# A change to a kernel

A Trainium2 kernel in Tile. Each change is traced through the code before it is run; then its result is given, and at the end why.

## The inputs

From the reference program:

~~~python
D_MODEL = 1024
BATCH = 1
SEQ = 1024
DEPTH = 2
CTX_LEN = 256
GRID_W = 64
D_MIX = D_MODEL
D_SSD = D_MIX // 2
SSD_HEAD_DIM = 64
SSD_HEADS = D_SSD // SSD_HEAD_DIM
SSD_GROUPS = 2
SSD_HPG = SSD_HEADS // SSD_GROUPS
SSD_STATE = 128
SSD_CONV = 3
SSD_CHUNK = 128
D_S5 = D_MIX - D_SSD
S5_CH = 16
S5_GROUPS = D_S5 // S5_CH
S5_STATE = 64
FFN_CONV = 3
D_FF = 2816
XBC_DIM = D_SSD + 2 * SSD_GROUPS * SSD_STATE
D_PROJ = D_SSD + XBC_DIM + 2 * SSD_HEADS + D_S5
NORM_EPS = 1e-6
kernel_name = 'hybrid_bidir_ssd_s5_flow_block'
~~~

The reference program's inputs, by name, type and shape:

~~~text
x: float32 [1, 1024, 1024]
c: float32 [1, 1024]
ctx: float32 [1, 256, 1024]
c_ctx: float32 [1024]
w_ada: float32 [2, 1024, 6144]
b_ada: float32 [2, 6144]
g_pre_mix: float32 [2, 1024]
g_post_mix: float32 [2, 1024]
g_pre_ffn: float32 [2, 1024]
g_post_ffn: float32 [2, 1024]
w_in: float32 [2, 1024, 2064]
ssd_conv_w: float32 [2, 3, 1024]
ssd_conv_b: float32 [2, 1024]
ssd_dt_bias: float32 [2, 2, 8]
ssd_a_log: float32 [2, 2, 8]
ssd_d: float32 [2, 8]
ssd_norm_g: float32 [2, 512]
s5_a_re: float32 [2, 2, 32, 64]
s5_a_im: float32 [2, 2, 32, 64]
s5_log_dt: float32 [2, 2, 32]
s5_b_re: float32 [2, 32, 64, 16]
s5_b_im: float32 [2, 32, 64, 16]
s5_c_re: float32 [2, 32, 16, 64]
s5_c_im: float32 [2, 32, 16, 64]
s5_d: float32 [2, 512]
s5_glu_w: float32 [2, 512, 512]
s5_glu_b: float32 [2, 512]
w_out: float32 [2, 1024, 1024]
ffn_w_up: float32 [2, 1024, 5632]
ffn_conv_w: float32 [2, 3, 5632]
ffn_conv_b: float32 [2, 5632]
ffn_w_down: float32 [2, 2816, 1024]
~~~

## The kernel

This version passes the check below. Parts that the changes do not touch are left out, as marked.

~~~python
import itertools
import math
from contextlib import ExitStack
import concourse.bass as bass
import concourse.tile as tile
from concourse import mybir
from concourse._compat import with_exitstack
F32 = mybir.dt.float32
F32R = mybir.dt.float32r
I32 = mybir.dt.int32
AF = mybir.ActivationFunctionType
OP = mybir.AluOpType
AX = mybir.AxisListType
P = 128
D = 1024
KT = D // P
SEQ = 1024
CTX = 256
TOK = SEQ + CTX
DEPTH = 2
NCH = TOK // P
NG = 32
GP = 16
# ... lines 24 to 27 left out
CA = TOK // 8 + GAP
# ... lines 29 to 34 left out
def dap(t, offset, dims):
    return bass.AP(tensor=t.tensor, offset=t.offset + offset, ap=[list(d) for d in dims])
class Queue:
    def __init__(self, kern, eng):
        self.kern, self.eng, self.last = kern, eng, None
# ... lines 40 to 61 left out
class Stream:
    def __init__(self, gen, out):
        self.gen, self.out = gen, out
    def step(self):
        next(self.gen, None)
    def fill(self, n):
        while len(self.out) < n:
            self.step()
    def take(self):
        return self.out.pop(0)
class Kern:
    def __init__(self, ctx, tc, I, out):
        self.ctx, self.tc, self.nc, self.I, self.out = ctx, tc, tc.nc, I, out
        self.dff = I["ffn_w_down"].shape[1]
        self.pe, self.sp = Queue(self, tc.nc.tensor), Queue(self, tc.nc.sync)
        self.bg, self.fg, self.late, self.flags, self.fgn, self.ytb = [], [], [], set(), 1, 2
        self.hold = None
        self.pause = False
    def pools(self):
        tc, ctx = self.tc, self.ctx
        self.const = ctx.enter_context(tc.tile_pool(name="const", bufs=1))
        self.par = ctx.enter_context(tc.tile_pool(name="par", bufs=2))
        self.tiny = ctx.enter_context(tc.tile_pool(name="tiny", bufs=1))
        self.wp = ctx.enter_context(tc.tile_pool(name="wp", bufs=2))
        self.act = ctx.enter_context(tc.tile_pool(name="act", bufs=1))
        self.units, self.unit_of = list(range(33)), {}
        self.psm = ctx.enter_context(tc.tile_pool(name="psm", bufs=4, space=bass.MemoryType.PSUM))
        self.pss = ctx.enter_context(tc.tile_pool(name="pss", bufs=4, space=bass.MemoryType.PSUM))
        self.dram = ctx.enter_context(tc.tile_pool(name="dram", bufs=1, space=bass.MemoryType.DRAM))
    def pool(self, name, bufs=1, **kw):
        return self.tc.tile_pool(name=name, bufs=bufs, reuse_waits="tile", **kw)
    def tick(self, n=1):
        for _ in range(n):
            late, self.late = self.late, []
            for k, f in late:
                if k:
                    self.late.append((k - 1, f))
                else:
                    f()
            for _ in range(self.fgn):
                while self.fg and next(self.fg[0], StopIteration) is StopIteration:
                    self.fg.pop(0)
            while self.bg and not self.pause:
                it = self.bg.pop(0)
                if next(it, StopIteration) is not StopIteration:
                    self.bg.append(it)
                    break
# ... lines 109 to 118 left out
    def flag(self, name, it):
        self.flags.add(name)
        def run():
            yield from it
            self.flags.discard(name)
        return run()
    def psum(self, name="ps"):
        return self.pss.tile([P, 512], F32, name=name, tag="ps")
# ... lines 127 to 206 left out
    def s5_tables(self, l, pool, pa):
        nc, I = self.nc, self.I
        v = nc.vector
        lam = self.par.tile([P, 2, 3, 32], F32, name="lam", bufs=1)
        pw = pool.tile([P, 2, 9, 32], F32, name="pw")
# ... lines 212 to 214 left out
        if True:
            if True:
                rows = pa.tile([32, 4, P], F32, name="rows", tag="big", bufs=3)
# ... lines 218 to 227 left out
                step = pa.tile([32, 2], F32, name="step")
# ... lines 229 to 272 left out
                fr = pa.tile([P, 2, 32], F32, name="fr")
# ... lines 274 to 294 left out
        T = dict(lam=lam, wt=self.dram.tile([P, GP, 2, 2, P], F32, name=f"wt{l}"),
                 ct=self.dram.tile([P, NG, 3 * P], F32, name=f"ct{l}"))
        self.T[l] = T
# ... lines 298 to 303 left out
    def s5_tabw(self, l, T, par, pool, engs, G=2, nb=2, lag=0):
        nc = self.nc
        pw, nC, bb, dcol = par
        def put(w, e, d):
# ... lines 308 to 313 left out
                ws = pool.tile([P, 2, 2 * P], F32, name="ws", bufs=3 if lag else 1)
# ... lines 315 to 329 left out
    def s5_tabc(self, l, T, par, pool, engs, G=2, nb=2, lag=0):
        nc, v = self.nc, self.nc.vector
        pw, nC, bb, dcol = par
# ... lines 333 to 346 left out
        def put(cc, bd, q, d, e):
# ... lines 348 to 388 left out
        for _ in range(4 + 4 * lag):
# ... lines 390 to 393 left out
    def s5_inputs(self, T, X, ut, pool):
        nc = self.nc
        nxt = None
        for i in range(9):
            cur, nxt = nxt, []
            if i < 8:
# ... lines 400 to 402 left out
                for g in (2 * i, 2 * i + 1):
                    W = pool.tile([P, 2, 2, P], F32, name="tabW", bufs=3)
                    self.sp.dma_start(W, T["wt"][:, g])
                    nxt.append(W)
            if i:
                for q in range(2):
                    g = 2 * i - 2 + q
                    for d in range(2):
                        ps = self.psum()
                        pv = ps[:, :2 * CA].rearrange("p (j c) -> p j c", j=2)
# ... lines 413 to 431 left out
        t = pool.tile([P, 2, 4, n], F32, name="sp")
# ... lines 433 to 465 left out
    def s5_save(self, X, xh, d):
        tail = self.sp.tail
# ... lines 468 to 472 left out
    def s5_out(self, T, ut, xh, yd, pool, c0=0):
# ... lines 474 to 476 left out
        for q in range(GP + 2):
# ... lines 478 to 493 left out
            if q % 4 == 0:
                Y = pool.tile([P, 8, CA], F32, name="Y8")
            r = 2 * (q % 2)
            ps = self.psm.tile([P, 512], F32, name="mm")
            pv = ps[:, :2 * CA].rearrange("p (j c) -> p j c", j=2)
# ... lines 499 to 511 left out
    def params(self, l, q):
        nc, I, par = self.nc, self.I, self.par
        v = nc.vector
        pr = self.prs[l] = {}
        rows = par.tile([P, P], F32, name="rows", tag="rows", bufs=3)
        segs = [("b_ada", 48), ("g_pre_mix", 8), ("g_post_mix", 8), ("g_pre_ffn", 8), ("g_post_ffn", 8),
# ... lines 518 to 525 left out
        ps = self.psum()
# ... lines 527 to 531 left out
        nt = 2 * self.dff // P
        n = 2 * nt
        fc = par.tile([P, 4 * nt], F32, name="fcols")
        fr = [par.tile([P, P], F32, name="frows", tag="rows", bufs=3) for _ in range(2)]
# ... lines 536 to 556 left out
    def cond(self):
        nc, v = self.nc, self.nc.vector
        rows = self.wp.tile([16, P], F32, name="crows", tag="raw")
        self.sp.dma_start(rows[0:8], dap(self.I["c"], 0, [[P, 8], [1, P]]))
        self.sp.dma_start(rows[8:16], dap(self.I["c_ctx"], 0, [[P, 8], [1, P]]))
        ps = self.psum()
# ... lines 563 to 567 left out
    def ada(self, l, pr, blocks, n1, ahead, gap=0):
# ... lines 569 to 572 left out
        nb = len(blocks)
        todo = [(i, k) for i in range(nb) for k in range(0, KT, n1)]
        raws, ps = {}, None
        for n in range(len(todo) + ahead):
            if n < len(todo):
                i, k = todo[n]
                if n1 == 1:
                    raw = self.unit(512).unsqueeze(1)
                else:
                    raw = self.wp.tile([P, n1, 512], F32, name="adaw", bufs=1)
# ... lines 583 to 585 left out
            if n >= ahead:
                i, k0 = todo[n - ahead]
                raw = raws.pop(n - ahead)
# ... lines 589 to 601 left out
        ps = self.psum()
# ... lines 603 to 608 left out
    def modvec(self, pr, which, k0=0, k1=KT):
# ... lines 610 to 624 left out
    def split(self, src, nk, n=P, eng=None):
        nc = self.nc
        raw = self.wp.tile([P, KT * P], F32, name="raw")
        hi = self.wp.tile([P, KT * P], F32R, name="whi")
        lo = self.wp.tile([P, KT * P], F32R, name="wlo")
        m = nk * n
        self.sp.last = nc.sync.dma_start(raw[:, :m].rearrange("p (k n) -> p k n", n=n), src)
        nc.scalar.copy(hi[:, :m], raw[:, :m])
        (eng or nc.vector).tensor_tensor(lo[:, :m], raw[:, :m], hi[:, :m].bitcast(F32), op=OP.subtract)
        f = lambda t: t[:, :m].rearrange("p (k n) -> p k n", n=n)
        return f(hi), f(lo)
    def mm3(self, ps, w, a, sl, first=True, last=True):
        mm = self.nc.tensor.matmul
        whi, wlo = w
        for k, (ahi, alo) in enumerate(a):
            mm(ps, whi[:, k], ahi[:, sl], start=first and k == 0, stop=False)
            mm(ps, whi[:, k], alo[:, sl], start=False, stop=False)
            i = mm(ps, wlo[:, k], ahi[:, sl], start=False, stop=last and k == len(a) - 1)
        self.pe.last = i
    def unit(self, n, dt=F32):
        i = self.units.pop(0)
        u = self.unit_at(i, n)
        self.unit_of[u.tensor.name] = i
        return u if dt is F32 else u.bitcast(dt)
    def unit_at(self, i, n):
        return self.act.tile([P, UN], F32, name="unit", tag=f"unit{i}")[:, :n]
    def free(self, *ts):
        for t in ts:
            u = self.unit_of.pop(t.tensor.name, None)
            if u is not None:
                self.units.append(u)
    def stats(self, xs, n, pool, bufs=3):
        nc, v = self.nc, self.nc.vector
        tmp = lambda name: pool.tile([P, n], F32, name=name, tag="nt", bufs=bufs)
        acc = tmp("sq")
        for k, x in enumerate(xs):
            self.sqsum(acc, x, k == 0, tmp)
        yield
        yield from self.rms(acc, n, len(xs) * P)
        return acc
# ... lines 665 to 671 left out
    def rsums(self, acc, n, cnt):
        nt = n // P
        ps = self.psum()
# ... lines 675 to 679 left out
    def rms(self, acc, n, cnt):
        nt = n // P
        rs = self.rsums(acc, n, cnt)
        yield
        for j0 in range(0, nt, 4):
            m = min(4, nt - j0)
            ps = self.psum()
            for j in range(m):
                self.pe.matmul(ps[:, j * P:(j + 1) * P], rs[:, j0 + j:j0 + j + 1].to_broadcast([P, P]), self.ident,
                                 start=True, stop=True)
            self.nc.scalar.copy(acc[:, j0 * P:(j0 + m) * P], ps[:, :m * P])
    def segs(self, t0, n):
        c = max(0, min(CTX - t0, n))
        return [(slice(a, b), r) for a, b, r in ((0, c, 1), (c, n, 0)) if a < b]
    def prenorm(self, xs, blk, R, A, B, out, pool, eng=None):
        for k in range(KT):
            out.append(self.split_act(self.normed(xs, k, blk, R, A, B, pool), blk[1], eng))
            yield
    def normed(self, xs, k, blk, R, A, B, pool):
        t = pool.tile([P, blk[1]], F32, name="pn_t", tag="nt")
        self.affine(t, xs[k], k, blk, R, A, B)
        self.free(xs[k])
        return t
    def affine(self, t, x, k, blk, R, A, B):
        t0, n, _ = blk
        self.nc.vector.tensor_tensor(t, x, R, op=OP.mult)
        for sl, r in self.segs(t0, n):
            self.nc.scalar.activation(t[:, sl], t[:, sl], AF.Identity, bias=B[:, k, r:r + 1], scale=A[:, k, r:r + 1])
    def halves(self, src, n, out, pool):
        h = n // 2
        v, g = self.nc.vector, self.nc.gpsimd
        lo, hi = slice(0, h), slice(h, n)
        out += [[] for _ in range(7)]
        for k in range(KT // 2):
            b1, b2 = src(k), src(k + 4)
            t12, t34 = self.unit(n), self.unit(n)
            t1, t2, t3, t4 = t12[:, lo], t12[:, hi], t34[:, lo], t34[:, hi]
            v.tensor_tensor(t1, b1[:, hi], b1[:, lo], op=OP.subtract)
            v.tensor_tensor(t3, b2[:, hi], b1[:, hi], op=OP.subtract)
            v.tensor_tensor(t2, b2[:, hi], t1, op=OP.subtract)
            v.tensor_tensor(t4, b2[:, lo], t2, op=OP.subtract)
            u = self.unit(n, F32R)
            self.nc.scalar.copy(u[:, lo], b1[:, lo])
            g.tensor_tensor(u[:, hi], b1[:, lo], u[:, lo].bitcast(F32), op=OP.subtract)
            out[0].append((u[:, lo], u[:, hi]))
            for t, eng, i, j in ((b2, v, 5, 6), (t12, g, 4, 1), (t34, v, 2, 3)):
                x, y = self.split_act(t, n, eng)
                out[i].append((x[:, lo], y[:, lo]))
                out[j].append((x[:, hi], y[:, hi]))
            self.free(t12, t34)
            yield
    def slot(self, pool):
        i, self.ring = self.ring, (self.ring + 1) % (self.nsw + 2)
        w = pool.tile([P, 2, 4 * P], F32R, name="ws", bufs=self.nsw) if i < self.nsw else \
            self.wp.tile([P, 2, 4 * P], F32R, name="ws", tag="wlo")
        return w[:, 0], w[:, 1]
    def split_to(self, w, x, eng):
        f = lambda t: t[:, :x.shape[1] * P].rearrange("p (k n) -> p k n", n=P)
        hi, lo = f(w[0]), f(w[1])
        self.nc.scalar.copy(hi, x)
        eng.tensor_tensor(lo, x, hi.bitcast(F32), op=OP.subtract)
        return hi, lo
    def lefts(self, srcs, out, pool):
# ... lines 743 to 753 stand in the diff
        yield
        while a[0] is not None:
            a21, a22, a11, a12 = a
            s1, s2 = self.unit(m), self.unit(m)
            g.tensor_tensor(s1, a21, a22, op=OP.add)
            put(a11, v)
            yield
            g.tensor_tensor(s2, s1, a11, op=OP.subtract)
            put(s2, v)
            yield
            g.tensor_tensor(a21, a11, a21, op=OP.subtract)
            put(a21, v)
            a = [load()]
            yield
            put(a22, g)
            a += [load(), load()]
            yield
            put(s1, v)
            self.free(s1)
            yield
            g.tensor_tensor(s2, a12, s2, op=OP.subtract)
            put(a12, g)
            a.append(load())
            yield
            put(s2, g)
            self.free(s2)
            yield
# ... lines 781 to 784 left out
            ps = self.psm.tile([P, 512], F32, name="mm")[:, :n // 2]
            self.mm3(ps, W.take(), b[i], slice(0, n // 2))
            return ps
        add = lambda o, ps, x: v.tensor_tensor(o, ps, x, op=OP.add)
# ... lines 789 to 796 left out
        ps = mul(4)
# ... lines 798 to 804 left out
    def split_act(self, t, n, eng=None, new=None):
        hi, lo = new or (self.unit(n, F32R), self.unit(n, F32R))
        self.nc.scalar.copy(hi, t)
        (eng or self.nc.vector).tensor_tensor(lo, t, hi.bitcast(F32), op=OP.subtract)
        return hi, lo
    def residual(self, blk, new):
        t0, n, _ = blk
# ... lines 812 to 816 left out
    def postnorm(self, xs, blk, G, pool, save, res=None, each=None):
        nc, v = self.nc, self.nc.vector
        t0, n, _ = blk
        R = yield from self.stats(xs, n, pool, self.nb)
        for k in range(KT):
            if res:
                xk = res[k]
            else:
                xk = pool.tile([P, n], F32, name="xk", tag="nt")
                self.sp.dma_start(xk, self.xd[:, k, t0:t0 + n])
            v.tensor_tensor(xs[k], xs[k], R, op=OP.mult)
            for sl, r in self.segs(t0, n):
                v.scalar_tensor_tensor(xs[k][:, sl], xs[k][:, sl], G[:, k, r:r + 1], xk[:, sl], op0=OP.mult, op1=OP.add)
            if save:
                self.sp.dma_start(self.xd[:, k, t0:t0 + n], xs[k])
            self.free(xk)
            if each:
                each(k)
            yield
    def load_block(self, blk, pool, copy):
        t0, n, _ = blk
        xt = pool.tile([P, KT, HB], F32, name="xt", tag="big", bufs=2)
        T = []
# ... lines 840 to 859 left out
        t0, n, _ = blk
# ... lines 861 to 866 left out
            ps = self.psm.tile([P, 512], F32, name="mm")[:, :n]
# ... lines 868 to 870 left out
    def proj_first(self, ws, a):
        o = [[(t0, n, self.psm.tile([P, 512], F32, name="mm")[:, :n]) for t0, n in BLK0[0][2]] for _ in ws]
# ... lines 873 to 877 left out
        def it(pieces):
# ... lines 879 to 882 left out
    def proj_u(self, w, H, m, blocks, ut, pool):
# ... lines 884 to 891 left out
        def put():
# ... lines 893 to 896 left out
    def split_dt(self, l):
        nc, g = self.nc, self.nc.gpsimd
        raw = self.wp.tile([P, KT, 16], F32, name="rawdt", tag="raw")
        self.sp.last = nc.sync.dma_start(raw, self.win(l, 1536, 16))
# ... lines 901 to 910 left out
        for _, t0, n, ps in self.proj(w, H, parts):
# ... lines 912 to 915 left out
        for _, t0, n, ps in self.proj(w, H, parts):
# ... lines 917 to 946 left out
    def proj_conv(self, W, H, i, parts, xbc, pr, halo, pool, pp, src=None):
# ... lines 948 to 974 left out
    def ssd_pre(self, dtT, pr, cumr, keep, pool, S):
        nc, v = self.nc, self.nc.vector
        W = NCH * 16
# ... lines 978 to 988 left out
        for c0, m, pv in pvs:
# ... lines 990 to 1005 left out
        self.after = v.scalar_tensor_tensor(v3(dA), v3(dt), -1.0, pr["ea"][:, None, :].to_broadcast([P, NCH, 16]),
                               op0=OP.mult, op1=OP.mult)
        yield
        ps = self.psum()
# ... lines 1010 to 1017 left out
        ps = self.psum()
# ... lines 1019 to 1029 left out
        ps = self.psum()
        self.pe.transpose(ps[:, :P], cum[:, :P], self.ident)
        self.pe.transpose(ps[:W - P, P:2 * P], cum[:, P:], self.ident)
        cr = pool.tile([P, 2 * P], F32, name="cr")
# ... lines 1034 to 1046 left out
        ps = self.psum()
# ... lines 1048 to 1098 left out
    def ssd_loads(self, c, dr, xbc, out, pool):
# ... lines 1100 to 1103 left out
        if out:
            C["R"] = []
            for d in range(2):
                R = pool.tile([P, 8, P], F32, name="R", bufs=5)
# ... lines 1108 to 1113 left out
    def ssd_first(self, C, hf, S, xbc, dr, pool):
# ... lines 1115 to 1130 left out
        for d, hp in ((0, C["hf"]), (1, C["hb"])):
            R = C["R"][d]
# ... lines 1133 to 1149 left out
    def ssd_second(self, C, pr, yp, pool):
# ... lines 1151 to 1158 left out
        Y = pool.tile([P, 4, P], F32, name="Y", tag="yt", bufs=self.ytb)
        nc.gpsimd.tensor_tensor(Y, C["xf"], pr["dcol"].unsqueeze(2).to_broadcast([P, 4, P]), op=OP.mult)
        v.tensor_tensor(Y, v4(yd), Y, op=OP.add)
# ... lines 1162 to 1169 left out
    def ssd_norm(self, yp, tok, xbc, Y, blks, pr, pool):
# ... lines 1171 to 1175 left out
        R = yield from self.stats([yp[:, k] for k in range(4)], 2 * P, pool, 2)
        for b, (t0, n, _) in enumerate(blks):
# ... lines 1178 to 1180 left out
            sl = slice(a - tok, e - tok)
# ... lines 1182 to 1195 left out
    def s5_gate(self, W, G, GS, segs, pieces, Y, pr):
        nc, v = self.nc, self.nc.vector
        for m in range(4):
# ... lines 1199 to 1201 left out
                ps = self.psm.tile([P, 512], F32, name="mm")[:, :n]
# ... lines 1203 to 1205 left out
            Y[4 + m] = self.unit(sum(n for _, n in segs))
            for o, n in segs:
                nc.scalar.activation(Y[4 + m][:, o:o + n].rearrange("p (c t) -> p c t", t=T8),
                                     s[:, o:o + n].rearrange("p (t c) -> p c t", t=T8), AF.Copy, scale=0.5)
            self.free(s, G[m])
            yield
        self.free(*itertools.chain(*GS))
    def wout(self, W, blk, y, new, mt, place=None, done=None):
        nc = self.nc
        a = []
        for k in range(KT):
            a.append(self.split_act(y[k], blk[1], new=place and place(k)))
            self.free(y[k])
        for m in range(KT):
            w = W()
            out = new()
            mt.append(out)
            for o, n in blk[2]:
                ps = self.psm.tile([P, 512], F32, name="mm")[:, :n]
                self.mm3(ps, w, a, slice(o, o + n))
                nc.scalar.copy(out[:, o:o + n], ps)
            if done:
# ... lines 1228 to 1313 stand in the diff
        f = pr["ffn"]
        cuts = [nt * i // ng for i in range(ng + 1)]
# ... lines 1316 to 1321 stand in the diff
                ft = s * nt + j
                c = pool.tile([P, n], F32, name="fc", bufs=2)
                nc.scalar.activation(c, r[s], AF.Identity, bias=f[3][:, ft:ft + 1], scale=f[1][:, ft:ft + 1])
                half.append(c)
# ... lines 1326 to 1336 stand in the diff
            v.tensor_tensor(half[0], half[0], half[1], op=OP.mult)
            yield
            g = pool.tile([P, 2, n], F32R, name="g", bufs=gsz + 1)
            nc.scalar.copy(g[:, 0], half[0])
            yield
            v.tensor_tensor(g[:, 1], half[0], g[:, 0].bitcast(F32), op=OP.subtract)
            out += [g[:, 0], g[:, 1]]
# ... lines 1344 to 1350 stand in the diff
                if i in (2, 5):
                    self.tick()
            for _ in post:
                pass
            G[j] = []
            post = gate(j, r, G[j])
            if self.nfr == 1:
                for _ in range(3):
                    next(post)
        def load():
            if todo:
                grp, m = todo.pop(0)
                raw = self.wp.tile([P, KT * P], F32, name="raw")[:, :len(grp) * 2 * P]
                raw = raw.rearrange("p (k n) -> p k n", n=2 * P)
                self.sp.last = nc.sync.dma_start(raw, dap(self.I["ffn_w_down"], (l * self.dff + grp[0] * P) * D + m * P,
                                                          [[D, P], [P * D, len(grp)], [1, 2 * P]]))
                raws.append(raw)
        du = [self.units.pop(0) for _ in range(2)]
        todo, raws = [(grp, m) for grp in groups for m in range(0, KT, 2)], []
        for _ in range(2):
            load()
        G, acc = {}, []
        for gi, grp in enumerate(groups):
            if gi + 1 == ng:
                before()
            for j in grp + groups[gi + 1][:1] if gi + 1 < ng else grp:
                if j not in G:
                    up(j)
            if gi + 1 == ng:
                self.free(*itertools.chain(*itertools.chain(*B)))
                for _ in post:
                    pass
            for m in range(KT):
                if gi + 1 == ng:
                    next(tail, None)
                if m % 2 == 0:
                    raw = raws.pop(0)
                if (gi * KT + m) % 3 < 2:
                    w = self.wp.tile([P, 2, 4 * P], F32R, name="wd", tag="whi")
                    w = w[:, 0], w[:, 1]
                else:
                    w = [self.unit_at(i, 4 * P).bitcast(F32R) for i in du]
                w = self.split_to(w, raw[:, :, m % 2 * P:m % 2 * P + P], v if l or m < 3 or m % 2 else nc.gpsimd)
                if m % 2:
# ... lines 1395 to 1401 stand in the diff
                    self.mm3(ps, w, [G[j] for j in grp], slice(o, o + c))
                    if gi == 0:
                        nc.scalar.copy(acc[m][:, o:o + c], ps)
                    else:
                        v.tensor_tensor(acc[m][:, o:o + c], ps, acc[m][:, o:o + c], op=OP.add)
                if gi + 1 == ng:
                    done(m, acc[m])
        for _ in tail:
            pass
        self.units += du
        return acc
    def mods(self, l, cbs, which, par=False, gap=0):
        if par:
            yield from self.params(l, self.sp)
        yield from self.ada(l, self.prs[l], cbs, 2, 1, gap)
        for w in which:
            self.modvec(self.prs[l], w)
    def chain(self, l, blk, mt, out, pool, res=None):
        pr = self.prs[l]
        A, B = pr["A2"], pr["ada"][:, 24:32]
        tmp = lambda name: pool.tile([P, blk[1]], F32, name=name, tag="nt", bufs=self.nb)
        R = None
        def each(k):
# ... lines 1425 to 1440 stand in the diff
        tmp = lambda name: pool.tile([P, n], F32, name=name, tag="nt")
        yield from self.rms(R[0], n, D)
        for k in range(KT):
            x, xk = tmp("xs"), tmp("xk")
            self.sp.dma_start(x, md[:, k])
            self.sp.dma_start(xk, self.xd[:, k, t0:t0 + n])
            yield
            v.tensor_tensor(x, x, R[0], op=OP.mult)
            for sl, r in self.segs(t0, n):
                v.scalar_tensor_tensor(x[:, sl], x[:, sl], G[:, k, r:r + 1], xk[:, sl], op0=OP.mult, op1=OP.add)
# ... lines 1451 to 1453 left out
        yield from self.rms(R[1], n, D)
        for k in range(KT):
# ... lines 1456 to 1458 left out
            self.affine(x, x, k, blk, R[1], A, B)
            self.sp.dma_start(hd[k], x)
            yield
    def stream_out(self, blk, md, R, G, pool):
        t0, n, _ = blk
        v = self.nc.vector
        tmp = lambda name: pool.tile([P, 4, P], F32, name=name, tag="nt")
# ... lines 1466 to 1485 left out
    def last_out(self, blk, R, G, pool):
        t0, n, _ = blk
        nc, v = self.nc, self.nc.vector
        res, rows, ps, xs = [], {}, {}, []
# ... lines 1490 to 1495 left out
        def tail():
# ... lines 1497 to 1504 left out
            self.free(*res)
        def keep(h, new):
            for j, o in turn(h, xs, new):
                ps[j, h] = o
                if j == n // P - 1 and h == 0:
                    ps[j, h] = self.unit(512)
                    nc.scalar.copy(ps[j, h], o)
        def done(m, x):
            self.sqsum(R, x, m == 0, lambda name: pool.tile([P, n], F32, name=name, tag="nt"))
            nc.scalar.activation(x, x, AF.Copy, scale=G[:, m, 0:1])
            xs.append(x)
            if m == 6:
                keep(0, self.psum)
        def finish():
            keep(1, lambda: self.psm.tile([P, 512], F32, name="mm"))
            yield
            rs = self.rsums(R, n, D)
            for h in range(2):
                for j in range(n // P):
                    ob = rows[j, h]
                    v.scalar_tensor_tensor(ob, ps[j, h], rs[:, j:j + 1], ob, op0=OP.mult, op1=OP.add)
# ... lines 1526 to 1540 stand in the diff
    def layer(self, l, H):
        nc, dr = self.nc, self.dram
        pr = self.prs[l]
        last = l == DEPTH - 1
        g = nc.gpsimd
        blks = BLK1 if last else BLK0
        yd = dr.tile([512, T8, CA], F32, name=f"yd{l}")
        xh = dr.tile([GP, 2, P, 2, CA], F32, name=f"xh{l}")
        ut = dr.tile([P, NG, CA], F32, name=f"ut{l}")
        xbc = dr.tile([12, P, TOK], F32, name=f"xbc{l}")
        ds = dict(xt=dr.tile([NCH, P, 768], F32, name=f"xt{l}"), hb=dr.tile([NCH, P, 512], F32, name=f"hb{l}"),
                  cum=dr.tile([NCH * 16, P], F32, name=f"cum{l}"))
        p0, p1 = [[(b, o, n) for o, n in BLK0[b][2]] for b in range(2)]
# ... lines 1554 to 1560 stand in the diff
                  [lambda m=m: self.split(self.win(l, 1552 + m * P), KT, eng=g) for m in range(4)] +
                  [lambda: self.split_dt(l)] + [tile_(c) for c in (8, 9, 10, 11, 4, 5, 6, 7, 0, 1, 2, 3)])
        if l == 0:
            W.ready.append(self.w2)
            W.fetch()
        with self.inp0 if l == 0 else ExitStack() as es0:
            pool = self.pin if l == 0 else es0.enter_context(self.pool(f"in{l}", side="right"))
            conv = lambda i, p, pp=None, src=None: self.proj_conv(W, H, i, p, xbc, pr, halo, pool, pp, src)
# ... lines 1569 to 1581 stand in the diff
                for m in range(2):
                    us.append(self.proj_u(W(m == 0), H, m, (p0, p1), ut, pu))
                    next(us[m])
            for it in us:
                for _ in it:
                    pass
                if not l and it is us[0]:
                    W.fetch()
            for m in range(len(us), 4):
                for _ in self.proj_u(W(), H, m, (p0, p1), ut, pu):
                    pass
            self.pause = True
            self.proj_dt(W(), H, p0 + p1, dtT)
# ... lines 1595 to 1603 stand in the diff
        with self.pool(f"inb{l}", side="right") as pool:
            conv = lambda i, p, pp=None: self.proj_conv(W, H, i, p, xbc, pr, halo, pool, pp)
            with self.pool(f"si{l}") as pu:
                it = self.s5_inputs(T, X, ut, pu)
                next(it)
                self.fg.insert(0, self.flag("in", it))
                conv(4, p0 + p1)
                conv(5, p0 + p1)
                while "in" in self.flags:
                    self.tick()
            self.pause = False
            nc.gpsimd.memset(X[:, :, 0:GP, 0], 0.0)
            def recur():
                yield from self.s5_scan(T, X, px)
                for d in range(2):
                    for m in range(4):
                        self.s5_pairs(T, X, d, m, True, post)
# ... lines 1621 to 1625 left out
            post = lefts.enter_context(self.pool(f"sp{l}"))
# ... lines 1627 to 1658 left out
        Y, mt = [[None] * KT for _ in range(2)], []
# ... lines 1660 to 1664 left out
        def work():
# ... lines 1666 to 1671 left out
            segs = [blks[0][2], [(0, blks[1][1])]]
# ... lines 1673 to 1675 left out
            G, GS = [[], []], [[], []]
# ... lines 1677 to 1709 left out
        bg = work()
# ... lines 1711 to 1717 left out
        for t in range(NCH + 2):
# ... lines 1719 to 1727 left out
            if first <= c < NCH:
# ... lines 1729 to 1731 left out
                if c % 2:
                    norms.append(self.ssd_norm(yp, (c - 1) * P, xbc, Y, blks, pr, pool))
                    next(norms[-1])
            fill(cur, 1)
            if t == 8:
                bg = itertools.chain(bg, self.wout(W, blks[0], Y[0], lambda: self.unit(blks[0][1]), mt))
            n = (4,4,5,5,5,5,5,3,2,2,2,2)[t]
            fill(bg, n // 2)
            for i in old:
                next(i, None)
            fill(bg, n - n // 2)
            if t > 6:
                self.tick(1)
        for i in norms:
            fill(i, 5)
        fill(bg, 100)
        rights.close()
        while self.bg:
# ... lines 1750 to 1762 stand in the diff
        hd = [[self.dram.tile([P, n1], F32, name=f"h{l}{b}{k}") for k in range(KT)] for b in range(2)]
        if last:
            R = self.wp.tile([P, 2, 512], F32, name="R", tag="adaw", bufs=1)
            R = R[:, 0], R[:, 1]
        else:
# ... lines 1768 to 1806 stand in the diff
                t = pn.tile([P, n1], F32, name="hk", tag="nt")
                self.sp.dma_start(t, hd[b][k])
# ... lines 1809 to 1820 stand in the diff
                yield
        def finish(acc, blk):
            yield from self.postnorm(acc, blk, pr["G2"], pn, True)
# ... lines 1824 to 1844 stand in the diff
        self.pools()
        self.consts()
        self.xd = self.dram.tile([P, KT, TOK], F32, name="xd")
        self.prs = [None] * 2
# ... lines 1849 to 1855 stand in the diff
            try:
                while True:
                    next(it)
            except StopIteration as e:
                return e.value
        self.inp0 = ExitStack()
        self.pin = self.inp0.enter_context(self.pool("in0", side="right"))
        with self.pool("r0", side="right") as pool, self.pool("nr0", 3, side="right") as p2, self.pool("s5a0") as pa:
# ... lines 1864 to 1867 left out
            ld = self.load_block(BLK0[0], pool, nc.scalar.copy)
# ... lines 1869 to 1871 left out
            for i in range(2):
                for _ in range(8):
                    next(ada[0])
                ws.append(self.split(self.win(0, (4 + i) * P), KT, eng=g))
            xt = run(ld)
# ... lines 1877 to 1890 left out
            R = run(st)
            run(ada[0])
            self.modvec(pr[0], "A1", 0, 4)
            pn = self.prenorm(xt, BLK0[0], R, pr[0]["A1"], pr[0]["ada"], H[0], p2, g)
            pf = self.proj_first(ws, H[0])
            for k in range(KT):
# ... lines 1897 to 1899 left out
                if k == 3:
                    run(ada[1])
                    self.hold = self.modvec(pr[0], "A1", 4, 8)
# ... lines 1903 to 1906 left out
            self.first = run(pf)
            xt1 = run(ld1)
            self.w2 = self.split(self.win(0, 6 * P), KT, eng=g)
            st = self.stats(xt1, HB, p2)
            next(st)
            run(par)
            next(tb)
            R = run(st)
            tp = run(tb)
            run(self.prenorm(xt1, BLK0[1], R, pr[0]["A1"], pr[0]["ada"], H[1], p2, g))
# ... lines 1917 to 1930 stand in the diff
        self.before.close()
@with_exitstack
def tile_flow_block(ctx: ExitStack, tc: tile.TileContext, ins, out):
    Kern(ctx, tc, ins, out).run()
_INS = ["x", "c", "ctx", "c_ctx", "w_ada", "b_ada", "g_pre_mix", "g_post_mix", "g_pre_ffn", "g_post_ffn",
        "w_in", "ssd_conv_w", "ssd_conv_b", "ssd_dt_bias", "ssd_a_log", "ssd_d", "ssd_norm_g",
        "s5_a_re", "s5_a_im", "s5_log_dt", "s5_b_re", "s5_b_im", "s5_c_re", "s5_c_im", "s5_d",
        "s5_glu_w", "s5_glu_b", "w_out", "ffn_w_up", "ffn_conv_w", "ffn_conv_b", "ffn_w_down"]
_OUTS = [((1, SEQ, D), "float32")]
def kernel(**inputs):
# ... lines 1941 to 1943 left out
    from concourse import mybir as _mybir
    from concourse.bass_utils import run_bass_kernel_spmd as _run
# ... lines 1946 to 1952 left out
    for i, (shape, dtype) in enumerate(_OUTS):
# ... lines 1954 to 1959 left out
~~~

## The check

Each version is built for the chip and then run in the instruction-level simulator with its race detector on. The run must end, and the outputs must be finite and agree with the reference within bounds. A version can fail by a data race, a semaphore race, a deadlock, NaN or inf, wrong values, a read of memory that it has not written, or a refusal by the build. The simulator fills memory that was never written with NaN and refuses most reads of bytes that still belong to an earlier tile. Tile gives a tile its slot at its first write; tiles of one tag take their slots in the order in which the code first writes them, while other ready work may be reordered; a deadlock over slots is found when the kernel is built.

## Change 1, to the kernel above

~~~diff
--- before.py
+++ after.py
@@ -743,11 +743,11 @@
         nc, v, g = self.nc, self.nc.vector, self.nc.gpsimd
         m = 4 * P
         todo = [(p, i) for p in srcs for i in (2, 3, 0, 1)]
-        put = lambda x, eng: out.append(self.split_to(self.slot(pool()), x.rearrange("p (k n) -> p k n", n=P), eng))
+        put = lambda x, eng: out.append(self.split_to(self.slot(pool), x.rearrange("p (k n) -> p k n", n=P), eng))
         def load():
             if todo:
                 p, i = todo.pop(0)
-                x = pool().tile([P, m], F32, name="rw", bufs=self.nrw)
+                x = pool.tile([P, m], F32, name="rw", bufs=self.nrw)
                 self.sp.last = nc.sync.dma_start(x.rearrange("p (k n) -> p k n", n=P), p[i // 2][:, i % 2 * 4:i % 2 * 4 + 4])
                 return x
         a = [load() for _ in range(4)]
@@ -1228,86 +1228,7 @@
                 done(m, out)
             yield
         self.free(*itertools.chain(*a))
-    def ffn(self, l, blk, h2, new, pr, pool, ng, before, tail, done, W):
-        nc, v = self.nc, self.nc.vector
-        t0, n, pieces = blk
-        nt = self.dff // P
-        F = 2 * self.dff
-        f = pr["ffn"]
-        cuts = [nt * i // ng for i in range(ng + 1)]
-        groups = [list(range(*c)) for c in zip(cuts, cuts[1:])]
-        gsz = max(len(x) for x in groups)
-        def up_tile(j):
-            half = []
-            for s in range(2):
-                ft = s * nt + j
-                w = self.split(dap(self.I["ffn_w_up"], l * D * F + ft * P, [[F, P], [P * F, KT], [1, P]]), KT, eng=nc.gpsimd if s or l else None)
-                c = pool.tile([P, n], F32, name="fc", bufs=self.fcb)
-                for o, m in pieces:
-                    row = CTX if t0 + o < CTX else 64
-                    ps = self.psm.tile([P, 512], F32, name="mm")[:, :m]
-                    self.mm3(ps, w, h2, slice(o, o + m))
-                    cp = c[:, o:o + m]
-                    nc.scalar.activation(cp, ps, AF.Identity, bias=f[3][:, ft:ft + 1], scale=f[1][:, ft:ft + 1])
-                    cr = cp.rearrange("p (r w) -> p r w", w=row)
-                    pv = ps.rearrange("p (r w) -> p r w", w=row)
-                    v.scalar_tensor_tensor(cr[:, :, 1:], pv[:, :, :row - 1], f[0][:, ft:ft + 1], cr[:, :, 1:],
-                                           op0=OP.mult, op1=OP.add)
-                    v.scalar_tensor_tensor(cr[:, :, :row - 1], pv[:, :, 1:], f[2][:, ft:ft + 1], cr[:, :, :row - 1],
-                                           op0=OP.mult, op1=OP.add)
-                half.append(c)
-                self.tick()
-            nc.scalar.activation(half[0], half[0], AF.Silu)
-            v.tensor_tensor(half[0], half[0], half[1], op=OP.mult)
-            g = pool.tile([P, 2, n], F32R, name="g", bufs=gsz + 1)
-            nc.scalar.copy(g[:, 0], half[0])
-            v.tensor_tensor(g[:, 1], half[0], g[:, 0].bitcast(F32), op=OP.subtract)
-            return g[:, 0], g[:, 1]
-        G, acc = {}, []
-        for gi, grp in enumerate(groups):
-            if gi + 1 == ng:
-                before()
-            wd = lambda m: dap(self.I["ffn_w_down"], (l * self.dff + grp[0] * P) * D + m * P,
-                               [[D, P], [P * D, len(grp)], [1, P]])
-            def load(m):
-                raw = self.unit(len(grp) * P).rearrange("p (k n) -> p k n", n=P)
-                self.sp.last = nc.sync.dma_start(raw, wd(m))
-                return raw
-            raws = [load(m) for m in range(2)] if gi + 1 < ng else []
-            for j in grp + (groups[gi + 1][:1] if gi + 1 < ng else []):
-                if j not in G:
-                    G[j] = up_tile(j)
-            if gi + 1 == ng:
-                self.free(*itertools.chain(*h2))
-            for m in range(KT):
-                if gi + 1 < ng:
-                    raw, wu = raws.pop(0), (self.unit(4 * P, F32R), self.unit(4 * P, F32R))
-                    w = self.split_to(wu, raw, v if m % 3 == 0 else nc.gpsimd)
-                    self.free(raw)
-                    if m + 2 < KT:
-                        raws.append(load(m + 2))
-                else:
-                    w, wu = self.split(wd(m), len(grp), eng=nc.gpsimd), ()
-                if gi == 0:
-                    acc.append(new())
-                if m % 2:
-                    self.tick()
-                for o, c in pieces:
-                    ps = self.psm.tile([P, 512], F32, name="mm")[:, :c]
-                    self.mm3(ps, w, [G[j] for j in grp], slice(o, o + c))
-                    if gi == 0:
-                        nc.scalar.copy(acc[m][:, o:o + c], ps)
-                    else:
-                        v.tensor_tensor(acc[m][:, o:o + c], ps, acc[m][:, o:o + c], op=OP.add)
-                self.free(*wu)
-                if gi + 1 == ng:
-                    done(m, acc[m])
-                    next(tail, None)
-                    if m >= KT - 3:
-                        W.step()
-        for _ in tail:
-            pass
-    def ffn_halves(self, l, blk, B, W, new, pr, pool, pw, ng, before, tail, done):
+    def ffn_halves(self, l, blk, B, W, new, pr, pool, ng, before, tail, done):
         nc, v = self.nc, self.nc.vector
         t0, n, pieces = blk
         nt = self.dff // P
@@ -1316,6 +1237,7 @@
         groups = [list(range(*c)) for c in zip(cuts, cuts[1:])]
         gsz = max(len(x) for x in groups)
         post = iter(())
+        rows = [(sl, CTX if r else 64) for sl, r in self.segs(t0, n)]
         def gate(j, r, out):
             half = []
             for s in range(2):
@@ -1326,11 +1248,12 @@
             yield
             for s in range(2):
                 ft = s * nt + j
-                cr, rr = half[s].rearrange("p (r w) -> p r w", w=64), r[s].rearrange("p (r w) -> p r w", w=64)
-                v.scalar_tensor_tensor(cr[:, :, 1:], rr[:, :, :63], f[0][:, ft:ft + 1], cr[:, :, 1:],
-                                       op0=OP.mult, op1=OP.add)
-                v.scalar_tensor_tensor(cr[:, :, :63], rr[:, :, 1:], f[2][:, ft:ft + 1], cr[:, :, :63],
-                                       op0=OP.mult, op1=OP.add)
+                for sl, w in rows:
+                    cr, rr = [t[:, sl].rearrange("p (r w) -> p r w", w=w) for t in (half[s], r[s])]
+                    v.scalar_tensor_tensor(cr[:, :, 1:], rr[:, :, :w - 1], f[0][:, ft:ft + 1], cr[:, :, 1:],
+                                           op0=OP.mult, op1=OP.add)
+                    v.scalar_tensor_tensor(cr[:, :, :w - 1], rr[:, :, 1:], f[2][:, ft:ft + 1], cr[:, :, :w - 1],
+                                           op0=OP.mult, op1=OP.add)
                 if s == 0:
                     nc.scalar.activation(half[0], half[0], AF.Silu)
                 yield
@@ -1344,7 +1267,7 @@
         def up(j):
             nonlocal post
             W.fill(self.nsw + 2)
-            r = [pw.tile([P, n], F32, name=f"fr{s}", bufs=self.nfr) for s in range(2)]
+            r = [pool.tile([P, n], F32, name=f"fr{s}", bufs=self.nfr) for s in range(2)]
             for i, _ in enumerate(self.seven(W, B, n, *r)):
                 next(post, None)
                 W.step()
@@ -1395,7 +1318,7 @@
                     load()
                 next(post, None)
                 if gi == 0:
-                    acc.append(new())
+                    acc.append(new(m))
                 self.tick()
                 for o, c in pieces:
                     ps = self.psm.tile([P, 512], F32, name="mm")[:, :c]
@@ -1425,16 +1348,9 @@
             nonlocal R
             R = R or tmp("sq")
             self.sqsum(R, mt[k], k == 0, tmp)
-        if l == DEPTH - 1:
-            yield from self.postnorm(mt, blk, pr["G1"], pool, True, res, each)
-            yield from self.rms(R, blk[1], D)
-        else:
-            yield from self.postnorm(mt, blk, pr["G1"], pool, True, res)
-            R = yield from self.stats(mt, blk[1], pool, self.nb)
-        if l == DEPTH - 1:
-            yield from self.halves(lambda k: self.normed(mt, k, blk, R, A, B, pool), blk[1], out, pool)
-        else:
-            yield from self.prenorm(mt, blk, R, A, B, out, pool)
+        yield from self.postnorm(mt, blk, pr["G1"], pool, True, res, each)
+        yield from self.rms(R, blk[1], D)
+        yield from self.halves(lambda k: self.normed(mt, k, blk, R, A, B, pool), blk[1], out, pool)
     def stream(self, blk, md, R, G, A, B, hd, pool):
         t0, n, _ = blk
         v = self.nc.vector
@@ -1526,15 +1442,19 @@
                     self.sp.dma_start(dap(self.out, (t0 - CTX + j * P) * D + h * 512, [[D, P], [1, 512]]), ob)
             yield
         return tail(), done, finish()
-    def s5_setup(self, l, side, engs):
-        with self.pool(f"tp{l}", side=side) as pt:
-            with self.pool(f"s5a{l}", side=side) as pa:
-                tp = yield from self.s5_tables(l, pt, pa)
-            with self.pool(f"tab{l}", side=side) as pb:
-                yield from self.s5_tabw(l, self.T[l], tp, pb, engs)
-                for _ in range(4):
-                    yield
-                yield from self.s5_tabc(l, self.T[l], tp, pb, engs)
+    def s5_start(self, l):
+        self.tabs = ExitStack()
+        pt = self.tabs.enter_context(self.pool(f"tp{l}", side="right"))
+        with self.pool(f"s5a{l}") as pa:
+            self.tp = yield from self.s5_tables(l, pt, pa)
+    def tables(self, l, tp):
+        v, g = self.nc.vector, self.nc.gpsimd
+        self.tab = ExitStack()
+        a = l, self.T[l], tp, self.tab.enter_context(self.pool(f"tab{l}")), itertools.cycle((v, v, g)), 4, 4, 2
+        def run():
+            yield from self.s5_tabw(*a)
+            yield from self.s5_tabc(*a)
+        return self.flag("tabs", run())
     def open_keep(self, l):
         es = ExitStack()
         return es, es.enter_context(self.pool(f"keep{l}", side="right"))
@@ -1554,7 +1474,7 @@
         pz = [(0, CTX, HB - CTX)] + p1 if last else p0 + p1
         halo = self.par.tile([P, 8, 2], F32, name="halo")
         lefts, es = ExitStack(), ExitStack()
-        rights, keep = self.open_keep(l) if l else self.keep0
+        rights, keep = self.keep
         S = {}
         tile_ = lambda c: lambda: self.split(self.win(l, c * P), KT, eng=g)
         W = Ahead([tile_(4 + i) for i in range(0 if l else 3, 4)] +
@@ -1569,13 +1489,15 @@
             for i in range(4):
                 conv(i, p0, None, self.first.pop(0) if l == 0 and i < 2 else None)
             if l:
-                while self.fg:
+                while self.fg or self.bg:
                     self.tick()
                 self.flush()
                 self.before.close()
                 self.fgn = 1
             T = self.T[l]
             dtT = self.unit(HB)
+        if l:
+            self.fg = [self.tables(l, self.tp)]
         with self.pool(f"u{l}") as pu:
             us = [self.proj_u(W(), H, 0, (p0, p1), ut, pu)] if l else []
             if not l:
@@ -1595,9 +1517,8 @@
             while "tabs" in self.flags:
                 self.tick()
             self.flush()
-        if l == 0:
-            self.tab.close()
-            self.tabs.close()
+        self.tab.close()
+        self.tabs.close()
         self.fgn = 1
         px = lefts.enter_context(self.pool(f"X{l}"))
         X = px.tile([P, 2, 32, CA + 1], F32, name="X")
@@ -1750,13 +1671,12 @@
             self.tick()
         self.nb = 3
         pn = es.enter_context(self.pool(f"n{l}", self.nb))
-        pm = es.enter_context(self.pool(f"m{l}", 8))
-        new = lambda: pm.tile([P, blks[0][1]], F32, name="acc")
+        pm = es.enter_context(self.pool(f"m{l}", 4))
+        n0, n1 = blks[0][1], blks[1][1]
+        new = lambda m: pm.tile([P, n0], F32, name="acc", tag=f"acc{m // 4}")
         mt1, H2 = [], [[], []]
-        n1 = blks[1][1]
-        fs, place = ExitStack(), None
-        pg = fs.enter_context(self.pool(f"f{l}", 2)) if last else None
-        pw = pg
+        fs = ExitStack()
+        pg = fs.enter_context(self.pool(f"f{l}", 2))
         nt, F = self.dff // P, 2 * self.dff
         self.ring, self.nsw, self.nrw, self.nfr = (0, 5, 6, 2) if last else (0, 3, 4, 1)
         md = [self.dram.tile([P, KT, n1], F32, name=f"md{l}{b}") for b in range(2)]
@@ -1768,39 +1688,35 @@
             R = [pn.tile([P, n1], F32, name=f"R{i}", bufs=1) for i in range(2)]
         up = lambda j: [dap(self.I["ffn_w_up"], l * D * F + (s * nt + j) * P, [[F, P], [P * F, KT], [1, P]]) for s in range(2)]
         ops = []
-        LW = Stream(self.lefts([up(j) for j in range(nt)] * (2 if last else 1), ops, lambda: pw), ops)
+        LW = Stream(self.lefts([up(j) for j in range(nt)] * 2, ops, pg), ops)
         def away(d):
             def done(m, x):
                 self.sqsum(R[0], x, m == 0, lambda name: pn.tile([P, n1], F32, name=name, tag="nt"))
                 self.sp.dma_start(d[:, m], x)
             return done
-        if last:
-            LW.step()
-            def place(k):
-                if k < 4:
-                    x = pg.tile([P, 2, n1], F32R, name="g", bufs=4)
-                    return x[:, 0], x[:, 1]
-                if k < 6:
-                    return [pg.tile([P, n1], F32R, name="fa", tag=f"fr{s}", bufs=2) for s in range(2)]
-                return [pg.tile([P, n1], F32R, name="fa", tag=t, bufs=b) for t, b in ((("fc", 2),) * 2, (("rw", 6),) * 2)[k - 6]]
+        LW.step()
+        def place(k):
+            if k < 4:
+                x = pg.tile([P, 2, n1], F32R, name="g", bufs=4)
+                return x[:, 0], x[:, 1]
+            fr, fc, rw, ac = [("fr0", "fr1"), self.nfr], [("fc",) * 2, 2], [("rw",) * 2, 6], [("acc1",) * 2, 4]
+            tags, bufs = ((fr, fr, fc, rw) if last else (fr, fc, ac, ac))[k - 4]
+            return [(pm if bufs == 4 else pg).tile([P, n1], F32R, name="fa", tag=t, bufs=bufs) for t in tags]
         res = self.residual(blks[0], lambda: self.unit(blks[0][1]))
-        it = self.wout(W, blks[1], Y[1], new, mt1, place, away(md[0]))
+        it = self.wout(W, blks[1], Y[1], lambda: new(0), mt1, place, away(md[0]))
         ch = self.chain(l, blks[0], mt, H2[0], pn, res)
         for i in range(7):
             fill(it, 1)
             fill(ch, 3)
-            if last and i < 5:
+            if i < 5:
                 LW.step()
         for i in (it, ch):
             fill(i, 100)
         self.before = es
         if not last:
-            pg = fs.enter_context(self.pool(f"f{l}", 2))
-            self.bg += [self.flag("A1", self.mods(1, range(4), ("A1",), True)),
-                        self.flag("s5", self.s5_setup(1, "right", itertools.repeat(g)))]
+            self.bg.append(self.flag("A1", self.mods(1, range(4), ("A1",), True)))
         self.fgn = 1 if last else 2
         self.fg = [self.stream(blks[1], md[0], R, pr["G1"], pr["A2"], pr["ada"][:, 24:32], hd[0], pn)]
-        self.fcb = 2
         H = [[], []]
         def load(b):
             def f(k):
@@ -1809,12 +1725,8 @@
                 return t
             return f
         def before():
-            nonlocal pw
-            while self.fg or "s5" in self.flags or "A1" in self.flags:
+            while self.fg or "A1" in self.flags:
                 self.tick()
-            if pw is None:
-                pw = fs.enter_context(self.pool(f"g{l}"))
-                LW.step()
         def first_next():
             for k in range(KT):
                 H[0].append(self.split_act(load(1)(k), n1, g if k % 2 else nc.vector))
@@ -1824,21 +1736,24 @@
             R = yield from self.stats(acc, blk[1], pn)
             yield from self.prenorm(acc, blk, R, self.prs[1]["A1"], self.prs[1]["ada"], H[1], pn)
         tail = self.halves(load(0), n1, H2[1], pn)
+        self.ffn_halves(l, blks[0], H2[0], LW, new, pr, pg, 8, before, tail, away(md[1]))
         if last:
-            self.ffn_halves(l, blks[0], H2[0], LW, new, pr, pg, pw, 8, before, tail, away(md[1]))
             self.fg.append(self.stream_out(blks[0], md[1], R[0], pr["G2"], pn))
             tail, done, fin = self.last_out(blks[1], R[0], pr["G2"], pn)
         else:
-            self.ffn(l, blks[0], H2[0], new, pr, pg, 8, before, tail, away(md[1]), LW)
             self.bg.append(self.mods(1, range(4, 12), ("G1", "A2", "G2"), False, 1))
             self.fg.append(self.stream(blks[0], md[1], R, pr["G2"], self.prs[1]["A1"], self.prs[1]["ada"], hd[1], pn))
             tail, done = first_next(), lambda m, x: None
-        acc = self.ffn_halves(l, blks[1], H2[1], LW, new, pr, pg, pw, 8, before, tail, done)
+        acc = self.ffn_halves(l, blks[1], H2[1], LW, new, pr, pg, 8, before, tail, done)
         self.fg.append(fin if last else finish(acc, blks[1]))
         while self.bg or last and self.fg:
             self.tick()
         self.flush()
         fs.close()
+        if not last:
+            self.keep = self.open_keep(l + 1)
+            self.bg.append(self.s5_start(l + 1))
+            next(self.bg[0])
         return H
     def run(self):
         nc, tc = self.nc, self.tc
@@ -1849,7 +1764,7 @@
         self.T = [None] * 2
         H = [[], []]
         v, g = nc.vector, nc.gpsimd
-        self.keep0 = self.open_keep(0)
+        self.keep = self.open_keep(0)
         self.tabs = ExitStack()
         pt = self.tabs.enter_context(self.pool("tp0", side="right"))
         def run(it):
@@ -1917,14 +1832,8 @@
             self.hold = None
             self.save_block(xt, BLK0[0])
             self.save_block(xt1, BLK0[1])
-        self.tab = ExitStack()
-        ptab = self.tab.enter_context(self.pool("tab0"))
-        def tabs():
-            a = 0, self.T[0], tp, ptab, itertools.cycle((v, v, g)), 4, 4, 2
-            yield from self.s5_tabw(*a)
-            yield from self.s5_tabc(*a)
         self.fgn = 1
-        self.fg = [self.flag("tabs", tabs())]
+        self.fg = [self.tables(0, tp)]
         self.bg = [self.mods(0, range(4, 12), ("G1", "A2", "G2"), False, 1)]
         for l in range(DEPTH):
             H = self.layer(l, H)
~~~

### Trace

1. The diff, in order.
 - `lefts`: `pool()` becomes `pool`; tags `ws`, `rw`, and through `slot` also `wlo`.
 - `ffn` is deleted. `ffn_halves` loses `pw`, takes `fr0`/`fr1` from `pool`, gains `rows`, and calls `new(m)`.
 - `gate`: the conv runs per segment with width 256 or 64.
 - `chain`: both layers take the `each`/`halves` path.
 - `s5_setup` is replaced by `s5_start` and `tables`; `keep0` becomes `keep`.
 - `layer`: the tables of layer 1 are built in `fg`; pool `m` holds `acc0` and `acc1`, 4 slots each; `pg` opens early for both layers; the `LW` steps and `place` run for layer 0 too.
 - `run`: uses `tables(0, tp)`.

2. Does `gate` shift across the wrong rows for the mixed block? In layer 0 block 0 holds 640 tokens, and `segs(0, 640)` gives (0:256, r=1) and (256:640, r=0). The widths are 256 (one row) and 64 (six rows). Block 1 starts at 640, so c = max(0, -384) = 0, leaving one segment of ten rows. In layer 1 block 0 starts at 256 and has c = 0. Every width divides its segment, and `cr[:, :, 1:]` pairs with `rr[:, :, :w - 1]`, the same taps as in the removed `up_tile`.

3. Is the half-width product legal for 640 tokens? `[:, :n // 2]` is 320 fp32, or 1280 bytes, inside a 2 KiB bank. The second block of layer 0 already took this path.

4. Does the early `pg` break `lefts`? `ops` and `pg` exist before `Stream(...)`, and a generator body runs only on the first `step()`, after `ring`, `nsw` and `nrw` are set. No name is missing.

5. `place` in layer 0. k = 0..3 take four `g` tiles. gsz is 3 for 22 tiles cut in 8, so `bufs=gsz + 1` agrees at 4. k = 4 takes `fr0` and `fr1` (nfr = 1), k = 5 two `fc`, and k = 6 and 7 four `acc1`. Outputs use `new(0)`, that is `acc0`, which `away` drains to DRAM. The `a` tiles therefore do not share a slot with the outputs. They last until the final `wout` matmul, m = 7.

6. The `LW` steps. In layer 0 `nsw` is 3, so `slot` runs a ring of `self.nsw + 2` = 5. Indices 0, 1, 2 take `ws` from `pg`; 3 and 4 take `self.wp.tile([P, 2, 4 * P], F32R, name="ws", tag="wlo")`. `wp` has `bufs=2`, so `wlo` has two slots.
 The first `LW.step()` only loads. The loop `if i < 5: LW.step()` then gives one put per trip:
 - i=0: `put(a11, v)`, index 0.
 - i=1: `put(s2, v)`, index 1.
 - i=2: `put(a21, v)`, index 2.
 - i=3: `put(a22, g)`, index 3, a `wlo` slot.
 - i=4: `put(s1, v)`, index 4, the other `wlo` slot.
 In layer 1 `nsw` is 5, so the same five puts end at index 4, still inside `pg`. The former layer 0 code took one step in `before` and three puts in the last down pass, exactly its `nsw`.

7. Does anything still need `wlo` after that? `fill(it, 1)` precedes each step, so i = 3 emits m = 3 and i = 4 emits m = 4. Then m = 5 and 6 follow at i = 5 and 6, and m = 7 in `fill(i, 100)`. Each calls `w = W()` and `mm3(ps, w, a, ...)`. The printed loaders in `W` other than `self.split_dt` call `self.split`, which writes `lo` into `name="wlo"`. The list entries for `w_out` and the body of `Ahead` are left out. It likely holds about one weight ahead of the one in use. On that basis w6 and w7 are first written after both `LW` tiles.

8. Can the two `LW` tiles be released first? Indices 3 and 4 are read only by `W.take()` in `seven`, in `ffn_halves`. Those matmuls write `mm` tiles of `psm`, and the `mm` tiles of `wout` m = 6 and 7 come earlier in the code. First writes of one tag keep code order, so the ffn `mm` tiles cannot precede those of `wout`. Even otherwise, the sums of `seven` go to `fr0`/`fr1`, held by `a` until m = 7 is done. The cycle: w6 or w7 waits for a `wlo` slot; the slot waits for an ffn matmul; that waits for the `mm` tile, and `fr0`, of a finished `wout`; `wout` waits for w6 or w7. One further fetch ahead would still leave w7 behind.

9. Do the units run out first? `lefts` holds `s2` after five puts, since `s1` is freed in the fifth. `halves` at k = 3 holds 21 + 9 = 30, plus `s2` makes 31 of 33. In the final group `du` adds 2, giving 33. This fits, provided nothing unseen keeps a unit.

10. Space. `pg` in layer 0: ws 3 × 4096 = 12288, rw 4 × 2048 = 8192, fr 2 × 2560 = 5120, fc 5120, g 4 × 5120 = 20480; 51200 bytes in all. The earlier `f0` and `g0` summed to the same, and the `s5` pools that shared the time are now opened later. The `const` and `act` totals are not printed, so no full sum can be formed.

11. Layer 1 tables. `next(self.bg[0])` opens `tp1` after `keep1` on the right, before `in1`. `while self.fg or self.bg` drains `s5_start`, closing `s5a1` before `self.before.close()`. `self.tp` is set before `tables(l, self.tp)`. `tab` and `tabs` close after the `"tabs"` loop. Pool nesting holds.

12. `chain` in layer 0: `each` accumulates `sqsum` on `mt[k]` after the residual add, then `rms` uses the total. This is the sum `stats` formed, so the values are unaffected.

13. Weighing. The conv, the units and the pool nesting close on printed lines. The five puts against `nsw` = 3 do not: both `wlo` slots go to operands first read in the ffn while `wout` still owes weights through `wlo`. The cycle does not depend on timing, only on the omitted `w_out` loader using `split`. The expected first failure is a slot deadlock found at build, with exhausted space as the lesser alternative.

Verdict before the run: it deadlocks (chance of passing: 14 in 100).

### Result

The version deadlocked.

~~~text
DeadlockException: Deadlock detected!
Tile ws_7965 (needed by I-7966, InstTensorCopy from kernel.py::739) is waiting for a slot of tag 'ws' (without tag= or offset=, a tile's tag is its name) of pool 'f0' (bufs=3); all of that tag's slots are held by ws_7291, ws_7379, ws_7467.
Tile rw_7968 (needed by I-7969, InstDMACopy from kernel.py::751) is waiting for a slot of tag 'rw' (without tag= or offset=, a tile's tag is its name) of pool 'f0' (bufs=4); all of that tag's slots are held by rw_7122, rw_7470, rw_7604, rw_7606.
Tile raw_7944 (needed by I-7945, InstDMACopy from kernel.py::1288) is waiting for a slot of tag 'raw' (without tag= or offset=, a tile's tag is its name) of pool 'wp' (bufs=2); all of that tag's slots are held by raw_7761, raw_7824.
Tile wlo_7763 (needed by I-7766, InstTensorTensor from kernel.py::633) is waiting for a slot of tag 'wlo' (without tag= or offset=, a tile's tag is its name) of pool 'wp' (bufs=2); all of that tag's slots are held by ws_7601, ws_7758.
Tile mm_7950 (needed by I-7951, InstMatmult from kernel.py::640) is waiting for a slot of tag 'mm' (without tag= or offset=, a tile's tag is its name) of pool 'psm' (bufs=4); all of that tag's slots are held by mm_7831, mm_7857, mm_7888, mm_7914.
If the tiles on a line above must be live at the same time, raise bufs= for their tag or give some of them another tag.
  line 1865, in kernel: with _tile.TileContext(nc) as tc:
~~~

## Trying a fix

Steps 6 to 8 found this. `ws_7291`, `ws_7379`, `ws_7467` fill the three `ws` slots of `f0`; `ws_7601` and `ws_7758`, ring indices 3 and 4, hold both `wlo` slots. `wlo_7763`, written by `split` at line 633, waits behind them. The added `if i < 5:` must follow `self.nsw`.

~~~diff
--- before.py
+++ after.py
@@ -1709,5 +1709,5 @@
             fill(it, 1)
             fill(ch, 3)
-            if i < 5:
+            if i < self.nsw:
                 LW.step()
         for i in (it, ch):
~~~

Layer 0 now makes three early puts, all in `f0`; `W.fill(self.nsw + 2)` makes the two `wlo` puts after the last `wout` weight. Layer 1 keeps five. Stopping after three leaves both `s1` and `s2` live, so `halves` at k = 3 needs 30 + 2 = 32 of 33 units, and 28 + 2 + 2 once `du` is taken. The later phase is unchanged. The newly ordered layer 1 tables remain the risk that the deadlock could have hidden. Chance of passing: 70 in 100.

The patched version passed the check.

The run confirms that three early puts in layer 0 remove the deadlock, and it also clears the forecast's worries about space and the layer 1 tables for this check; the patched version was not run on a chip. The patch cures the fault. It gives up the early preparation of two left operands in layer 0, which `W.fill(self.nsw + 2)` now makes.

## Why change 1 failed

The order comes from the text of the check and the holders from the message: tiles of one tag are first written in code order, and here a slot is freed only after its tile's last reader. So prefetched tiles may not hold so many slots of a tag that the work ahead of their first reader is left without a slot that it needs.

Before the change layer 0 was protected because it made only three puts, its `nsw`, and made them after `wout`, at `if m >= KT - 3: W.step()` in the old `ffn`.

On a chip. The build stops while the instructions are being ordered, so no program exists and nothing reaches a chip.

The trace in hindsight. The trace's forecast of a deadlock was right. Step 6 decided it by running the five puts against `nsw` = 3, and steps 7 and 8 closed the cycle. Recounted, the 51200 bytes for `pg`, the 320-column product and the ring indices 0 to 4 hold.

Step 7 rested on left-out lines, the `w_out` list entries and the body of `Ahead`, and the message bears out its reading. Step 2 rested on unprinted block tables. Step 13 kept exhausted space as the lesser alternative; the patched version, with the same pools, settles that it fits, and its run also clears the conv, unit and pool-nesting doubts for the simulator.

To carry over. When a prefetch moves ahead of a phase that still allocates from a shared tag, count the prefetch's tiles against its private slots first. Tiles that spill into the shared tag and whose readers come behind that phase must leave the phase the slots that it needs; here they took both.
